# A change to a kernel

A Trainium2 kernel in Tile. Each change is traced through the code before it is run; then its result is given, and at the end why.

## The inputs

From the reference program:

~~~python
D_MODEL = 1024
BATCH = 1
SEQ = 512
DEPTH = 1
DEC_BATCH = 1
DEC_SEQ = 64
PAST_LEN = 256
CHUNK = 64
Q_BLOCK = 128
EPS = 1e-6
SSD_HEADS = 8
SSD_HEAD_DIM = 64
SSD_WIDTH = SSD_HEADS * SSD_HEAD_DIM
SSD_GROUPS = 2
D_STATE = 128
CONV_W = 4
CONV_DIM = SSD_WIDTH + 2 * SSD_GROUPS * D_STATE
MLA_HEADS = 8
QK_NOPE = 64
QK_ROPE = 32
V_HEAD = 64
Q_LORA = 256
KV_LORA = 128
MLA_WIDTH = MLA_HEADS * V_HEAD
ROPE_BASE = 10000.0
MIX_WIDTH = SSD_WIDTH + MLA_WIDTH
S_Z = SSD_WIDTH
S_XBC = S_Z + CONV_DIM
S_DT = S_XBC + SSD_HEADS
S_Q = S_DT + Q_LORA
IN_PROJ = S_Q + KV_LORA + QK_ROPE
D_FF = -(-(8 * D_MODEL) // (3 * 256)) * 256
kernel_name = "hybrid_ssd_mla_streaming_step"
~~~

The reference program's inputs, by name, type and shape:

~~~text
x_prompt: float32 [1, 512, 1024]
x_sample: float32 [1, 64, 1024]
cache_mla_ckv: float32 [1, 1, 256, 128]
cache_mla_krope: float32 [1, 1, 256, 32]
state_ssm: float32 [1, 1, 8, 64, 128]
state_conv: float32 [1, 1, 3, 1024]
w_in: float32 [1, 1024, 1960]
w_uq: float32 [1, 256, 768]
w_uk: float32 [1, 128, 8, 64]
w_uv: float32 [1, 128, 8, 64]
w_out: float32 [1, 1024, 1024]
norm_mix: float32 [1, 1024]
q_norm: float32 [1, 256]
kv_norm: float32 [1, 128]
ssd_norm: float32 [1, 512]
conv_w: float32 [1, 4, 1024]
conv_b: float32 [1, 1024]
dt_bias: float32 [1, 8]
a_log: float32 [1, 8]
d_skip: float32 [1, 8]
norm_ffn: float32 [1, 1024]
w_gate: float32 [1, 1024, 2816]
w_up: float32 [1, 1024, 2816]
w_down: float32 [1, 2816, 1024]
norm_final: float32 [1024]
~~~

## The kernel

This version passes the check below. Parts that the changes do not touch are left out, as marked.

~~~python
from contextlib import ExitStack
import numpy as np
import concourse.bacc as bacc
import concourse.bass as bass
import concourse.tile as tile
from concourse import mybir
from concourse.bass_utils import run_bass_kernel_spmd
from concourse._compat import with_exitstack
F32 = mybir.dt.float32
F32R = mybir.dt.float32r
AF = mybir.ActivationFunctionType
ALU = mybir.AluOpType
AX = mybir.AxisListType.X
PSUM = bass.MemoryType.PSUM
DRAM = bass.MemoryType.DRAM
P = 128
D = 1024
KT = D // P
TP, TS = 512, 64
T = TP + TS
TH = T // 2
PAST = 256
NKEY = T + PAST
H = 8
LQ, LKV = 256, 128
NOPE, ROPE, HD = 64, 32, 64
DFF = 2816
FT = DFF // P
FH = FT // 2
EPS = 1e-6
SCALE = (NOPE + ROPE) ** -0.5
UPW = 3 + TP + 3 + TS
LAST = 18
C_NM, C_NF, C_NL, C_QN, C_KN, C_SN = 0, 8, 16, 24, 26, 27
C_CW, C_CB, C_DS, C_DB, C_AL, C_N = 31, 63, 71, 75, 83, 91
WT_XBC, WT_Z = 0, 8
SM_M = 48
ORDER_CONV = "c3 c6 D c0 c2 U K R c4 c1 c5 c7 Q"
ORDER_SSD = "z0 a4 e4 b4 a0 z2 z1 s4 e0 a1 e1 z3 b0 P g4 s0 a2 g0 b1 s1 v0 v1 e2 a3 e3 g1 p0 b2 q00 k00 k01 q01 p1 k11 s2 b3 s3 g3 g2 k10 q10"
ORDER_ATT = "q11 N S03 y0 y1 y2 S01 S02 S00 S04 S13 y3 T00 X t0 S12 S11 T02 T01 F0 S14 p2 q20 V0 k20 k21 q21 S23 S10 W0 p3 T11 S24 S22 q30 F2 T12 T10 S21 k30 q31 k31 F3 S20 t1 V1 W1 S33 S32 T20 S30 t2 T21 T22 S34 V2 W2 T32 S31 F4 F5 F7 T31 T30 t3 F6 W3 V3"
ORDER_FFN = "O0 O1 Q0 G0 O2 x0 O3 Q1 Q3 O5 x1 Q2 O4 Q4 O6 x2 O7 Q5 x3 Q7 Q6"
@with_exitstack
def hybrid_layer_kernel(ctx: ExitStack, tc: tile.TileContext, a, o):
    nc = tc.nc
    pe, act, dve, pool, sp = nc.tensor, nc.scalar, nc.vector, nc.gpsimd, nc.sync
    def open_pool(name, **kw):
        p = tc.tile_pool(name=name, reuse_waits="tile", **kw)
        return p, p.__enter__()
    def close(p):
        p.__exit__(None, None, None)
    cst = ctx.enter_context(tc.tile_pool(name="cst", bufs=1))
    tpool = ctx.enter_context(tc.tile_pool(name="tpool", bufs=7))
    wpool = ctx.enter_context(tc.tile_pool(name="wpool", bufs=8))
    midp = ctx.enter_context(tc.tile_pool(name="midp", bufs=1))
    cpool = ctx.enter_context(tc.tile_pool(name="cpool", bufs=5))
    a_, apool = open_pool("apool", bufs=4)
    y_, ypool = open_pool("ypool", bufs=4, side="right")
    dpool = ctx.enter_context(tc.tile_pool(name="dpool", bufs=1, space=DRAM))
    psA_, psA = open_pool("psA", bufs=2, space=PSUM)
    def slot(pl, tag, name, **kw):
        return pl.tile([P, 2, T], F32, tag=tag, name=name, **kw)
    def tmp(name, w=T):
        return tpool.tile([P, UPW], F32, tag="t", name=name)[:, :w]
    def halves(ap):
        return ap.rearrange("p (a b) -> p a b", a=2)
    par = cst.tile([P, C_N], F32, name="par")
    act.dma_start(par, a["par"])
    act.preload_act_table_set("natural_log_exp_and_others")
    ident = cst.tile([P, P], F32, name="ident")
    upper = cst.tile([P, P], F32, name="upper")
    ones = cst.tile([P, P], F32, name="ones")
    pool.memset(ones, 1.0)
    epsb = cst.tile([P, 1], F32, name="epsb")
    pool.memset(epsb, EPS)
    nepsb = cst.tile([P, 1], F32, name="nepsb")
    pool.memset(nepsb, -0.5 * EPS)
    def col(c):
        return par[:, c : c + 1]
    wout, win = [wpool], [wpool]
    def wslot(wp, name, dt=F32):
        return wp.tile([P, 1024], dt, tag="w", name=name)
    def split_weights(raw, name, wp=None):
        n = raw.shape[1]
        hi, lo = (wslot(wp or wout[0], f"{z}_{name}", F32R)[:, :n] for z in ("wh", "wl"))
        act.copy(hi, raw)
        dve.tensor_tensor(lo, raw, hi.bitcast(F32), ALU.subtract)
        return hi, lo
    def weights(src, n, name):
        raw = wslot(win[0], f"wr_{name}")
        sp.dma_start(raw[:, :n], src)
        return split_weights(raw[:, :n], name)
    def product(ps, terms, n, start=True, stop=True, m=P):
        last = len(terms) - 1
        for k, ((whi, wlo), (xhi, xlo)) in enumerate(terms):
            for i, (w, x) in enumerate(((whi, xhi), (whi, xlo), (wlo, xhi))):
                for hf in range(2):
                    pe.matmul(
                        ps[:m, hf, :n], w, x[:, hf * n : (hf + 1) * n],
                        start=start and k == 0 and i == 0, stop=stop and k == last and i == 2,
                    )
    def wk(w, k, m=P):
        return tuple(z[:, k * m : (k + 1) * m] for z in w)
    def hilo(s):
        r = s.bitcast(F32R)
        return r[:, 0], r[:, 1]
    def split_scaled(s, src, g):
        act.activation(s.bitcast(F32R)[:, 0], src, AF.Copy if g is None else AF.Identity, scale=1.0 if g is None else g)
        if g is None:
            dve.tensor_tensor(s.bitcast(F32R)[:, 1], src, s[:, 0], ALU.subtract)
        else:
            dve.scalar_tensor_tensor(s.bitcast(F32R)[:, 1], src, g, s[:, 0], ALU.mult, ALU.subtract)
    def sum_squares(ssq, src, first):
        if first:
            act.activation(ssq, src, AF.Square)
        else:
            q = tmp("sq", src.shape[1])
            act.activation(q, src, AF.Square)
            dve.tensor_tensor(ssq, ssq, q, ALU.add)
    def mm_tile(name):
        return psA.tile([P, 2, 512], F32, tag="mm", name=name)
    def channel_sums(ssq, ps):
        for hf in range(2):
            pe.matmul(ps[:, hf, :TH], ones, ssq[:, hf * TH : (hf + 1) * TH], start=True, stop=True)
        return ps
    def norm_steps(R, src, n, view=lambda z: z, eps=True):
        w = R.shape[1] if len(R.shape) == 2 else T
        y0, nv, u = (view(tmp(f"nr_{z}", w)) for z in "yvu")
        def first():
            act.activation(y0, src, AF.Ln, scale=1.0 / n, bias=epsb if eps else 0.0)
            dve.tensor_scalar(nv, src, -0.5 / n, -0.5 * EPS if eps else 0.0, ALU.mult, ALU.add)
            act.activation(y0, y0, AF.Exp, scale=-0.5)
            act.activation(u, y0, AF.Square)
        def second():
            dve.tensor_tensor(u, u, nv, ALU.mult)
            dve.scalar_tensor_tensor(R, u, 1.5, y0, ALU.add, ALU.mult)
        return first, second, nv
    def norm_half(R, src, n, view=lambda z: z):
        first, second, nv = norm_steps(R, src, n, view)
        first()
        second()
        return nv
    def norm_factor(R, ps, n):
        norm_half(halves(R), ps[:, :, :TH], n, halves)
    NF = 3
# ... lines 145 to 148 left out
    R1 = cst.tile([P, T], F32, name="R1")
    R1h = halves(R1)
    pss = [psS.tile([P, 2, 512], F32, name=f"ps_first{i}") for i in range(2)] + [mm_tile("ps_first2")]
# ... lines 152 to 154 left out
    xsd, bc, sz = (midp.tile([P, 4, T], F32, tag=z, name=z) for z in ("xsd", "bc", "sz"))
    xrs = []
    for k in range(KT):
# ... lines 158 to 160 left out
        wr = st.tile([P, NF * P], F32, tag="raw", name=f"wr_first{k}", bufs=KT)
        wh = st.tile([P, NF * P], F32R, tag="hi", name=f"wh_first{k}")
        wl = st.tile([P, NF * P], F32R, tag="lo", name=f"wl_first{k}")
# ... lines 164 to 177 left out
    ckv = ckp.tile([P, 2, NKEY], F32R, name="ckv")
    krall = ckp.tile([ROPE, NKEY], F32, name="krall")
    qk_, qkp = open_pool("qkp", bufs=1, side="right")
    qk_bufs = [
        (qkp.tile([100, 2, T], F32, name=f"qs{i}"), qkp.tile([100, 2, NKEY], F32, name=f"ks{i}")) for i in range(2)
# ... lines 183 to 209 left out
    def small_ps(tag, name):
        return psb.tile([P, 512], F32, tag=tag, name=name)
    def norm_ps():
        return psb.tile([P, 2, 512], F32, tag="nm", name="ps_norm", bufs=1)
    def steps(order, **do):
        for z in order.split():
            do[z[0]](*(int(i) for i in z[1:]))
    def in_tile(t, m=P):
        w = weights(a["w_in"][t][:, : KT * m], KT * m, f"in{t}")
        ps = mm_tile(f"ps_in{t}")
        product(ps, [(wk(w, k, m), xs[k]) for k in range(KT)], TH, m=m)
        return ps[:m, :, :TH]
    k1, k2, kr1, kr2, kt, qt0, qt1 = (
        rotp.tile([P, T], F32, name=z) for z in ("k1", "k2", "kr1", "kr2", "kt", "qt0", "qt1")
    )
    wsm = rotp.tile([P, KT, SM_M], F32, name="w_small")
# ... lines 226 to 257 left out
    NCH = 5
    NC8 = NCH * H
    g1 = lambda name, w=NC8: ckp.tile([P, w], F32, name=name)
    ch = lambda z: z.rearrange("p (c h) -> p c h", h=H)
    dt, e, s1, qq, acc = g1("dt"), g1("sp_e"), g1("sp_s"), g1("sp_q"), g1("sp_a")
    ea, dA, cum, ncum = g1("ea", H), g1("dA"), g1("cum"), g1("ncum")
    cumT = ckp.tile([NC8, P], F32, name="cumT")
    cumD = dpool.tile([NC8, P], F32, name="cumD")
    def step_sizes():
        pdt = small_ps("sc", "ps_dt")
# ... lines 268 to 291 left out
    def step_sums():
        pcum = small_ps("sc", "ps_cum")
        pe.matmul(pcum[:, :NC8], upper, dA, start=True, stop=True)
        dve.tensor_copy(cum, pcum[:, :NC8])
        dve.tensor_scalar(ncum, pcum[:, :NC8], -1.0, None, ALU.mult)
    def step_rows():
        pct = small_ps("sc", "ps_cumT")
        pe.transpose(pct[:NC8, :P], cum, ident)
        dve.tensor_copy(cumT, pct[:NC8, :P])
        pool.dma_start(cumD, cumT)
    hcw = cst.tile([P, 40], F32, name="hcw")
    dve.tensor_scalar(hcw, par[:, C_CW : C_CW + 40], 0.5, None, ALU.mult)
    hist = cst.tile([P, 8, 3], F32, name="hist")
    sp.dma_start(hist, a["state_convT"])
    nconv = cst.tile([P, 8, 6], F32, name="nconv")
    def conv_tile(t):
        ps = in_tile(WT_XBC + t)
# ... lines 309 to 326 left out
    def k_rope():
        kr = (kr1, kr2)
        c16, s16 = cs[0:16, 0], cs[0:16, 1]
        for i, (f, g, op) in enumerate(((c16, s16, ALU.subtract), (s16, c16, ALU.add))):
            dve.tensor_tensor(kr[i][0:16], k1[0:16], f, ALU.mult)
            dve.tensor_tensor(kt[0:16], k2[0:16], g, ALU.mult)
            dve.tensor_tensor(kr[i][0:16], kr[i][0:16], kt[0:16], op)
            pool.dma_start(krall[i * 16 : i * 16 + 16, :T], kr[i][0:16])
        pool.dma_start(krall[:, T:], a["cache_kropeT"])
        pool.dma_start(o["kropeT"], krall[:, :T])
# ... lines 337 to 359 left out
    def bank(tag, name):
        return (psq if tag == "sc" else psh).tile([P, 512], F32, tag=tag, name=name, bufs={"sc": 3, "pp": 3, "hm": 2}[tag])
    def product_halves(terms, n, name, evac, hfs=(0, 1)):
        for hf in hfs:
            ps = bank("hm", f"{name}_{hf}")
            cols = slice(hf * n, (hf + 1) * n)
            for k, ((whi, wlo), (xhi, xlo)) in enumerate(terms):
                for i, (w, x) in enumerate(((whi, xhi), (whi, xlo), (wlo, xhi))):
                    pe.matmul(
                        ps[:, :n], w, x[:, cols], start=k == 0 and i == 0, stop=k == len(terms) - 1 and i == 2,
                    )
            evac(ps[:, :n], cols)
    def z_tile(t):
        w = weights(a["w_in"][WT_Z + t], 1024, f"z{t}")
        zh, th = tmp(f"zh{t}"), tmp(f"zt{t}")
        def evac(ps, cols):
            dve.scalar_tensor_tensor(zh[:, cols], ps, 0.5, R1[:, cols], ALU.mult, ALU.mult)
        product_halves([(wk(w, k), xs[k]) for k in range(KT)], TH, f"ps_z{t}", evac)
        act.activation(th, zh, AF.Tanh)
        dve.scalar_tensor_tensor(sz[:, t], th, 1.0, zh, ALU.add, ALU.mult)
    ssd_, sd = open_pool("ssd", bufs=2, side="right")
    hs = sd.tile([P, 512], F32, tag="hT", name="h_s0", bufs=3)
# ... lines 382 to 384 left out
    def chunk_a(c):
        L = P if c < 4 else TS
        t0 = c * P
        tk = slice(t0, t0 + L)
        cb = sd.tile([P, H, P], F32, tag="cumb", name=f"cumb{c}")
        sp.dma_start(cb, cumD[c * H : c * H + H].unsqueeze(0).to_broadcast([P, H, P]))
        el = sd.tile([P, H], F32, tag="el", name=f"el{c}")
        act.activation(el, cb[:, :, L - 1], AF.Exp)
        ecp = sd.tile([P, 4, P], F32, tag="ecp", name=f"ecp{c}")
# ... lines 394 to 399 left out
        xdt = sd.tile([P, 512], F32, tag="xdt", name=f"xdt{c}")
# ... lines 401 to 404 left out
        pb = bank("sc", f"ps_b{c}")
# ... lines 406 to 408 left out
        bt = sd.tile([P, 256], F32, tag="bt", name=f"bt{c}")
        act.copy(bt[:L], pb[:L, :256])
        half[c] = L, tk, cb, ecp, el, xdt, pb, bt
    def chunk_e(c):
        L, tk, cb, ecp, el, xdt, pb, bt = half.pop(c)
# ... lines 414 to 417 left out
        E = sd.tile([P, H, P], F32, tag="E", name=f"E{c}")
# ... lines 419 to 421 left out
        xw = sd.tile([P, 512], F32, tag="xw", name=f"xw{c}")
# ... lines 423 to 435 left out
        py = bank("pp", f"ps_y{c}")
# ... lines 437 to 453 left out
    def chunk_s(c):
# ... lines 455 to 459 left out
        hn = sd.tile([P, 512], F32, tag="hT", name=f"h_{c}", bufs=3)
# ... lines 461 to 472 left out
    def gate(c):
        L = P if c < 4 else TS
        tk = slice(c * P, c * P + L)
        yv = xsd[:, :, tk]
        dve.tensor_tensor(yv, yv, sz[:, :, tk], ALU.mult)
        q = tmp(f"ysq{c}", 4 * L).rearrange("p (t l) -> p t l", t=4)
        act.activation(q, yv, AF.Square)
        ps = bank("pp", f"ps_g{c}")[:, :L]
        for t in range(4):
            pe.matmul(ps, ones, q[:, t], start=t == 0, stop=t == 3)
        act.copy(ssy[:, tk], ps)
    KTILES = [(i * P, P) for i in range(4)] + [(TP, TS), (T, P), (T + P, P)]
# ... lines 485 to 501 left out
        qs, ks = qk_bufs[p % 2]
# ... lines 503 to 508 left out
        def evac_q(ps, cols):
            for j in range(2):
                (dve.tensor_copy if j else act.copy)(qs[0:64, j, cols], ps[64 * j : 64 * j + 64])
        def evac_k(ps, cols):
            for j in range(2):
                act.copy(ks[0:64, j, cols], ps[64 * j : 64 * j + 64])
# ... lines 515 to 519 left out
    def table():
        act.preload_act_table_set("natural_log_exp_and_others")
# ... lines 522 to 527 left out
    def soft(p, i, scs, nk):
        n = len(scs)
        mx = ap_.tile([P, 2], F32, tag="mx", name="mx", bufs=4)
        sm = ap_.tile([P, 2], F32, tag="sm", name="sm", bufs=4)
        pr = ap_.tile([P, n, nk], F32, tag=f"pr{i}", name=f"pr_{p}_{i}", bufs=2)
# ... lines 533 to 543 left out
        qs, ks = qks[p]
# ... lines 545 to 558 left out
    SBLOCKS = ((0, 0, TS), (1, TS, P), (2, TS + P, P))
    def turn(p, b0):
        bs = ((0,), (1,), (2, 3))[b0]
        w = sum(4 - b for b in bs) * P
        pt = ap_.tile([P, 2, w], F32, tag=f"pt{bs[0]}", name=f"pt{p}_{bs[0]}")
        for j in range(2):
            pp, k = bank("pp", f"ptp{p}_{bs[0]}_{j}"), 0
            for b in bs:
                pts[p, b, j] = pt[:, j, k : k + (4 - b) * P]
                for i in range(b, 4):
                    pe.transpose(pp[:, k : k + P], prs[p, i][:, j, b * P : b * P + P], ident)
                    k += P
            (dve.tensor_copy if j else act.copy)(pt[:, j], pp[:, :w])
    def turn_s(p):
        pt = ap_.tile([P, 3 * P], F32, tag="pts", name=f"pts{p}")
        pp = bank("pp", f"ptp{p}_s")
        for b, k0, kn in SBLOCKS:
            pe.transpose(pp[:kn, b * P : b * P + P], prs[p, 4][:, 0, k0 : k0 + kn], ident)
        act.copy(pt[:TS, :P], pp[:TS, :P])
        dve.tensor_copy(pt[:, P : 3 * P], pp[:, P : 3 * P])
        pts[p, 4] = pt
    def cat(p, pv, q):
        if p not in ocs:
            ocs[p] = slot(cpool, "c", f"cat_o{p}")
        o = ocs[p]
        act.copy(o.bitcast(F32R)[:, 0, q], pv)
        dve.tensor_tensor(o.bitcast(F32R)[:, 1, q], pv, o[:, 0, q], ALU.subtract)
    def values(p):
        pv = bank("pp", f"pv{p}")
        for b in range(4):
            for j in range(2):
                h = 2 * p + j
                pe.matmul(
                    pv[64 * j : 64 * j + 64, b * P :], V[b][:, h * HD : (h + 1) * HD], pts[p, b, j],
                    start=b == 0, stop=True, skip_group_check=b > 0,
                )
        cat(p, pv, slice(0, TP))
    def values_s(p):
        pv = bank("pp", f"pvs{p}")[:, :TS]
        for b, k0, kn in SBLOCKS:
            for j in range(2):
                h = 2 * p + j
                pe.matmul(
                    pv[64 * j : 64 * j + 64], V[4 + b][:kn, h * HD : (h + 1) * HD],
                    pts[p, 4][:kn, b * P + j * TS : b * P + j * TS + TS], start=b == 0, stop=b == 2,
                )
        cat(p, pv, slice(TP, T))
    w_o, begun = {}, set()
    def out_tile(hfs, t):
        terms = []
        for hf in hfs:
            if (hf, t // 2) not in w_o:
                w_o[hf, t // 2] = weights(a["w_out"][hf, t // 2], 1024, f"out{hf}_{t}")
            w = tuple(z[:, t % 2 * 512 : t % 2 * 512 + 512] for z in w_o[hf, t // 2])
            x = cat_y if hf == 0 else [hilo(ocs[k]) for k in range(4)]
            terms += [(wk(w, k), x[k]) for k in range(4)]
        begun.add(t)
        def evac(ps, cols):
            dve.tensor_tensor(x2[t][:, cols], ps, x2[t][:, cols], ALU.add)
        product_halves(terms, TH, f"ps_o{hfs[-1]}_{t}", evac)
    cat_y, x2, x2t = [], [], []
    Ry = tmp("Ry")
    def norm_y():
        for hf in range(2):
            cols = slice(hf * TH, (hf + 1) * TH)
            norm_half(Ry[:, cols], ssy[:, cols], 512)
    def cat_tile(t):
        dve.scalar_tensor_tensor(xsd[:, t], xsd[:, t], col(C_SN + t), Ry, ALU.mult, ALU.mult)
        s = slot(ypool, "a1", f"cat_y{t}")
        split_scaled(s, xsd[:, t], None)
        cat_y.append(hilo(s))
    def load_x2():
        for i2, tag in enumerate(("bc", "sz")):
            z = midp.tile([P, 4, T], F32, tag=tag, name=f"x2_{i2}")
            sp.dma_start(z, a["xT"][:, 4 * i2 : 4 * i2 + 4])
            x2t.append(z)
            x2.extend(z[:, j] for j in range(4))
    ocs = {}
    steps(
        ORDER_ATT, g=gate, N=norm_y, y=cat_tile, X=load_x2, S=scores, T=turn, t=turn_s, V=values, W=values_s,
        F=lambda t: out_tile((0,), t), **pairs,
    )
    close(att_)
    close(qk_)
    close(ck_)
    close(a_)
    w2pool = ctx.enter_context(tc.tile_pool(name="w2pool", bufs=10, reuse_waits="tile"))
    xop = ctx.enter_context(tc.tile_pool(name="xop", bufs=1, reuse_waits="tile"))
    fz = midp.tile([P, 4, T], F32, tag="xsd", name="fz")
    ss2, ss3 = fz[:, 0], fz[:, 1]
    R2, R2h = R1, R1h
    XB11, XB21, XB22, XT1, XT3, XT2, XT4 = range(7)
    xops = {}
    def x_operands(kp):
        last = len(xops) == 3
        if last:
            close(y_)
            pl = ctx.enter_context(tc.tile_pool(name="xop_last", bufs=1, reuse_waits="tile"))
        z = (pl if last else xop).tile([P, 2, 7, TH], F32, name=f"xop{kp}")
        zr = z.bitcast(F32R)
        e, d, t13, t24 = (tmp(f"xv{kp}_{i}").rearrange("p (a b) -> p a b", a=2) for i in range(4))
        for i, v in enumerate((e, d)):
            act.activation(v, halves(x2[2 * kp + i]), AF.Identity, scale=col(C_NF + 2 * kp + i))
        dve.tensor_tensor(t13[:, 0], e[:, 1], e[:, 0], ALU.subtract)
        dve.tensor_tensor(t13[:, 1], e[:, 1], d[:, 1], ALU.subtract)
        dve.tensor_tensor(t24[:, 0], d[:, 1], t13[:, 0], ALU.subtract)
        dve.tensor_tensor(t24[:, 1], d[:, 0], t24[:, 0], ALU.subtract)
        for v, r in ((e[:, :1], XB11), (d, XB21), (t13, XT1), (t24, XT2)):
            r = slice(r, r + v.shape[1])
            act.copy(zr[:, 0, r], v)
            dve.tensor_tensor(zr[:, 1, r], v, z[:, 0, r], ALU.subtract)
        xops[kp] = zr
    def gu_weights(f):
        r1, r2, s1, s2 = (wslot((w2pool, wpool)[f > 0], f"gu{f}_{z}") for z in range(4))
        sp.dma_start(r2, a["w_gu"][f, :, 1])
        gu_dma.append(sp.dma_start(r1, a["w_gu"][f, :, 0]).ins)
        l, r = (lambda z: z[:, :512]), (lambda z: z[:, 512:])
        dve.tensor_tensor(l(s1), l(r2), r(r2), ALU.add)
        dve.tensor_tensor(l(s2), l(r2), l(r1), ALU.subtract)
        dve.tensor_tensor(r(s1), l(s1), l(r1), ALU.subtract)
        dve.tensor_tensor(r(s2), r(r1), r(s1), ALU.subtract)
        a22 = wslot(w2pool, f"gu{f}_a22", F32R)
        act.copy(l(a22), r(r2))
        out = {"A22": (l(a22), r(a22))}
        for names, w in (("A11", "A12"), r1), (("S1", "S2"), s1), (("S3", "S4"), s2):
            w = split_weights(w, f"gu{f}_{names[0]}", wp=w2pool)
            for i, n in enumerate(names):
                out[n] = tuple(z[:, 512 * i : 512 * i + 512] for z in w)
        dve.tensor_tensor(r(a22), r(r2), l(a22).bitcast(F32), ALU.subtract)
        return out
    w_gu, squared, gu_dma = {}, [], []
    def square(t):
        sum_squares(ss2, x2[t], not squared)
        squared.append(t)
    def prefetch(f):
        w_gu[f] = gu_weights(f)
    def last_out(t):
        hfs = (1,) if t in begun else (0, 1)
        if t == 6:
            with tc.issue_after(gu_dma[0]):
                out_tile(hfs, t)
        else:
            out_tile(hfs, t)
    steps(ORDER_FFN, G=prefetch, O=last_out, Q=square, x=x_operands)
    KPS = tuple(int(z[1]) for z in ORDER_FFN.split() if z[0] == "x")
    PRODUCTS = (("A11", XB11), ("A12", XB21), ("S4", XB22), ("A22", XT4), ("S1", XT1), ("S2", XT2), ("S3", XT3))
    def block_product(ps, w, i, kps=KPS, first=True, last=True, onto=False):
        n, xi = PRODUCTS[i - 1]
        for kp in kps:
            (whi, wlo), x = wk(w[n], kp), xops[kp][:, :, xi]
            for j, (p, q) in enumerate(((whi, x[:, 0]), (whi, x[:, 1]), (wlo, x[:, 0]))):
                pe.matmul(
                    ps, p, q, start=not onto and first and kp == kps[0] and j == 0,
                    stop=onto or (last and kp == kps[-1] and j == 2), skip_group_check=onto,
                )
    def fbank(tag, name):
        return bank(tag, name)[:, :TH]
    prod, Ri = {}, fz[:, 2]
    HC = [slice(hf * TH, (hf + 1) * TH) for hf in range(2)]
    def combine(i, ps, g, u):
        gl, gr, ul, ur = g[:, :TH], g[:, TH:], u[:, :TH], u[:, TH:]
        if i == 1:
            act.copy(gl, ps)
            return
        for out, other in {6: ((ul, gl),), 2: ((gl, gl),), 5: ((ur, ul),), 3: ((gr, ur),), 7: ((ur, ur), (ul, ul)), 4: ((ul, ul),)}[i]:
            dve.tensor_tensor(out, other, ps, ALU.add)
    ORDER = (1, 6, 2, 5, 3, 7, 4)
    def gu_first():
        f, w = 0, w_gu.pop(0)
        g, u = tmp(f"g{f}"), tmp(f"u{f}")
        b = [fbank(tag, f"ps_p0_{i}") for tag, i in zip(("sc", "pp", "sc", "pp", "sc", "pp", "hm"), ORDER)]
        for n, kp in enumerate(KPS[:3]):
            for ps, i in zip(b, ORDER):
                block_product(ps, w, i, [kp], n == 0, False)
        for ps, i in zip(b, ORDER):
            block_product(ps, w, i, KPS[3:], False)
            combine(i, ps, g, u)
        for hf in range(2):
            ps = fbank("hm", "ps_n2")
            pe.matmul(ps, ones, ss2[:, hf * TH : (hf + 1) * TH], start=True, stop=True)
            cols = HC[hf]
            nv = norm_half(R2[:, cols], ps, D)
            act.mul(ss3[:, cols], nv, -2.0 * D * EPS / P)
            dve.scalar_tensor_tensor(Ri[:, cols], nv, -2.0, R2[:, cols], ALU.mult, ALU.mult)
        act.preload_act_table_set("silu_and_others")
        dve.tensor_tensor(g, g, R2, ALU.mult)
        finish(f, g, u)
    def finish(f, g, u):
        act.activation(g, g, AF.Silu)
        dve.tensor_tensor(u, u, g, ALU.mult)
        s = slot(cpool, "c", f"pr{f}")
        split_scaled(s, u, None)
        prod[f] = hilo(s)
    def gu_steps(f):
        w = w_gu.pop(f) if f in w_gu else gu_weights(f)
        g, u = tmp(f"g{f}"), tmp(f"u{f}")
        gl, gr, ul, ur = g[:, :TH], g[:, TH:], u[:, :TH], u[:, TH:]
        x, y, z = fbank("sc", f"ps_x{f}"), fbank("pp", f"ps_y{f}"), fbank("pp", f"ps_z{f}")
        def m1():
            block_product(x, w, 1)
            act.copy(gl, x)
        def m6():
            block_product(x, w, 6, onto=True)
            act.copy(ul, x)
        def m7():
            block_product(z, w, 7)
            act.copy(ur, z)
        def m2():
            block_product(y, w, 2)
            dve.tensor_tensor(gl, y, gl, ALU.add)
            dve.tensor_tensor(gl, gl, R2[:, :TH], ALU.mult)
        def m5():
            block_product(x, w, 5, onto=True)
            dve.tensor_tensor(ur, x, ur, ALU.add)
        def m4():
            block_product(z, w, 4, onto=True)
            dve.tensor_tensor(ul, z, ul, ALU.add)
        def m3():
            block_product(x, w, 3, onto=True)
            dve.tensor_tensor(gr, x, R2[:, TH:], ALU.mult)
            finish(f, g, u)
        return m1, (m4, m3), (m6, m7, m2, m5)
    wout[0] = w2pool
    def down_terms(fs, t):
        w = weights(a["w_down"][t][:, fs[0] * P : (fs[-1] + 1) * P], len(fs) * P, f"d{fs[0]}_{t}")
        return [(wk(w, k), prod[f]) for k, f in enumerate(fs)]
    def down_half(ps, terms, cols, first=True, last=True):
        for k, ((whi, wlo), (xhi, xlo)) in enumerate(terms):
            for i, (w, x) in enumerate(((whi, xhi), (whi, xlo), (wlo, xhi))):
                pe.matmul(
                    ps, w, x[:, cols], start=first and k == 0 and i == 0, stop=last and k == len(terms) - 1 and i == 2,
                )
    def down(fs):
        for t in range(KT):
            terms = down_terms(fs, t)
            for hf, cols in enumerate(HC):
                ps = fbank(("hm", "sc", "pp")[(2 * t + hf) % 3], f"ps_d{fs[0]}_{t}")
                down_half(ps, terms, cols)
                if fs[0] == 0:
                    dve.tensor_tensor(x2[t][:, cols], x2[t][:, cols], Ri[:, cols], ALU.mult)
                dve.tensor_tensor(x2[t][:, cols], ps, x2[t][:, cols], ALU.add)
    CUTS = (0, 5, 10, 14, LAST, FT)
    PARTS = tuple(range(i, j) for i, j in zip(CUTS, CUTS[1:]))
    gu_first()
    late = ()
    for part in PARTS:
        for f in part:
            if f:
                first, rest, middle = gu_steps(f)
                for step in (first, *late, *middle):
                    step()
                late = rest
            if f == part[0] and f:
                for step in late:
                    step()
                late = ()
                down(prev)
        prev = part
    for step in late:
        step()
    act.preload_act_table_set("natural_log_exp_and_others")
    NL = len(prev)
    wd = [weights(a["w_dlast"][i], 1024, f"dl{i}") for i in range(NL)]
    def last_terms(t):
        return [(wk(wd[(t * NL + k) // KT], (t * NL + k) % KT), prod[f]) for k, f in enumerate(prev)]
    R3 = R1
    sql = tmp("sq_last")
    parts = [slice(0, 320), slice(320, T)]
    def lbank(tag, name, i):
        return bank(tag, name)[:, : parts[i].stop - parts[i].start]
    def add(t, i, ps):
        y = x2[t][:, parts[i]]
        dve.tensor_tensor(y, ps, y, ALU.add)
    def gain(t, i):
        y = x2[t][:, parts[i]]
        act.activation(y, y, AF.Identity, scale=col(C_NL + t))
    def outs(i, t, r, rp):
        y = x2[t][:, parts[i]]
        if t == KT - 1:
            dve.scalar_tensor_tensor(y, y, col(C_NL + t), r, ALU.mult, ALU.mult)
        elif t in POOLS[i]:
            pool.tensor_tensor(y, y, rp, ALU.mult)
        else:
            dve.tensor_tensor(y, y, r, ALU.mult)
    SENDS = ((2, sp), (3, act), (4, sp), (5, act), (0, sp), (6, act), (7, sp), (1, act))
    def send(i, t, n, q):
        q.dma_start(o["yT"][:, t : t + n, parts[i]], x2t[t // 4][:, t % 4 : t % 4 + n, parts[i]])
    POOLS = ((0, 1), (0, 1))
    ORDERS = ((0, 4, 1, 5, 2, 3, 6, 7), (0, 2, 3, 1, 4, 5, 6, 7))
    OUTS = {3: (0, 1), 4: (2, 3, 4), 5: (5, 6), 6: (7,)}
    ps = [lbank(tag, f"ps_l0_{t}", 0) for t, tag in enumerate(("hm", "hm", "sc", "pp"))]
# ... lines 850 to 872 left out
    NP = 4
    def packed(ps, x, start, stop):
        for hf in range(2):
            pe.matmul(ps[64 * hf : 64 * hf + 64, :W2], ones[:, :64], x[:, hf * W2 : (hf + 1) * W2], start=start, stop=stop)
    def done(i, r, rp):
        for k, t in enumerate(ORDERS[i]):
            yield lambda: outs(i, t, r, rp)
    with tc.manual_schedule(engines={pe.engine, dve.engine, pool.engine, act.engine}):
        pn0, pn1 = lbank("sc", "ps_n3_0", 0), bank("pp", "ps_n3_1")
        first, second, _ = norm_steps(pn0, pn0, D, eps=False)
        q = []
        sent = [set(), set()]
        def out(i, k, r, rp):
            t = ORDERS[i][k]
            outs(i, t, r, rp)
            sent[i].add(t)
            if i == 0 and t ^ 1 in sent[i]:
                send(i, t & 6, 2, sp)
# ... lines 891 to 912 left out
        first, second, _ = norm_steps(Rp, pn1[:, :W2], D, eps=False)
# ... lines 914 to 916 left out
        for _ in range(7):
# ... lines 918 to 931 left out
def _places(text):
    for z in text.split():
        a, _, b = z.partition("-")
        yield from range(int(a), int(b or a) + 1)
def issue_in_order(tc, nc):
    engines = {"PE": nc.tensor, "DVE": nc.vector, "ACT": nc.scalar, "POOL": nc.gpsimd, "SP": nc.sync}
    info = mybir.DependencyInfo(mybir.DependencyClass.NoSync, mybir.DependencyReason.DATA)
    for name, text in ISSUE.items():
        made = [i for i in nc.cur_bb.bb.instructions if i.engine == engines[name].engine]
        order = list(_places(text))
        for a, b in zip(order, order[1:]):
            tc.add_manual_dep(made[b], made[a].name, info, reason="issue order")
ISSUE = {
# ... lines 945 to 955 left out
1105-1108 1074 1229-1237 1119-1120 1238 1241 1239-1240 1242-1252 1157 1111-1114 1109-1110 1253-1264 1158 1176
1265-1276 1115-1118 1159-1161 1177-1179 1162-1175 1277-1285 1289-1290 1180-1183 1188-1189 1184-1187 1205-1206
1190-1192 1227 1193-1198 1291-1297 1199-1201 1228 1202-1204 1286-1288 1207-1223 1318-1319 1224-1226 1298-1317
1330-1333 1342-1343 1348-1355 1344-1347 1320-1329 1334-1341 1356-1463 1572 1464-1499 1575 1500-1523 1581-1582
1524-1554 1573-1574 1555-1558 1560-1571 1559 1583 1578-1580 1599-1601 1620 1584-1586 1605-1607 1626 1576-1577
1596-1598 1590-1592 1611-1613 1632-1634 1621 1587-1589 1608-1610 1602-1604 1623-1624 1593-1595 1614-1616 1635-1637
1629-1631 1617-1619 1638 1627-1628 1647 1622 1641-1643 1658 1656 1653-1655 1648 1625 1644 1659 1639-1640 1649-1651
1645-1646 1660-1669 1657 1682 1652 1694-1705 1683-1693 1670-1681 1730-1741 1706-1710 1718-1729 1711-1717 1754-1765
1742-1753 1766-1777 1790-1801 1778-1789 1802-1825 1850 1862-1873 1838-1839 1826-1837 1840-1849 1851-1861 1874-1909
1922-1932 1910-1921 1934 1946-1957 1933 1935-1945 1958-1969 1982-1993 1970-1981 1994-2030 2042-2065 2093-2094
2031-2041 2095-2096 2078-2091 2097-2106 2066-2077 2108-2114 2107 2092 2115-2117 2123-2137 2118-2122 2138
""",
    "DVE": """
48 1 0 2-4 7 5-6 10 9 8 11 13 12 15 14 16-17 19 30 18 20 23 22 49 21 24 58 25 85 26-29 31-33 35 67 36 34 106 37 68-69
# ... lines 970 to 977 left out
302-303 300 296 309 306 326 362 304 327 312-313 308 328 363 323 310 305 301 311 314 322 329 367 324 330 364 320 315
365 336 325 337 321 331 333 366 341 340 338 332 334 346 345 342 335 339 344 349 352 358 343 350 377 359 347 351 368
353 360 354 361 356 355 348 357 369-373 376 374 390 375 382 378 383-384 389 379 385-387 380 397 405 381 388 391 394
393 398 395 392 399 401 420 396 402-403 400 406 404 408 407 462 412 409-410 417 464 414 418 416 413 421 411 423 422
419 424-425 428 426-427 415 431 429 432-433 430 463 434 438 436 435 437 442 465 439 443 441 440 466 444 451 446 467
452 468 453 447 454-455 469 473 456 475 477 448 457 474 478 476 458 472 488 470 479 481 445 489-490 449 492 480 471
495 491 538 450 485 459 493 487 460 494 482 500 507 503 486 505 461 497 508 504 506 502 510 496 501 518 509 483
519-520 570 521 484 548 515 555 511 522-523 517 524 516 545 526 512 498 537 525 527 513 499 542 528-529 514 532 565
547 573 563 533 560 552 543 557 562 577 530 540 558 539 568 579 550 534 541 531 580 575 553 544 549 535 578 546 551
567 572 554 588 556 584 589-590 559 581 561 591 564
""",
    "ACT": """
0-5 8 6-7 11 10 9 13 12 16 14-15 19 17-18 21 20 24 23 40 22 44 25-26 52 27-31 56 32-36 50 48 41 49 60 42-43 45-46 51
# ... lines 991 to 994 left out
176 167 190 177 192 173 178-179 193 188 195 194 182 196 183 200 191 184 197 208 185 199 227 201-202 213 215-216 203
217-218 209 205 219 234 198 206 204 211 220 214 207 233 221 240-241 223 228 243-244 242 226 271 222 224 229 235 231
230 225 272 237-239 236 245 251 246 252 248 278 247 255 254 249-250 232 257-259 256 261 253 262-264 268-270 260
265-267 273-276 284 277 280-282 285 293 287 283 279 286 288 291 289 302 290 292 294-296 330 298 300 297 301 303-304
299 305-307 309-310 308 312 331 311 316-317 313 315 314 318 332 319 333 320 322 321 337-338 323-325 334 336 335 326
339 327 341 340 346 344 347 345 348-350 328 355-356 329 353-354 357 359 358 342-343 364 362 365-366 363 367-368 351
375 352 376 371 360 372 369 361 370 377-380 373 381-386 390 374 391 387 389 392 388 394 393 399 397 400 395 398 401
396 402-403 408-409 406 404 407 405 410-412 417-418 413 415-416 414 419-421 428-429 422 424-425 423 430-432 426
433-439 443 427 444 440 442 445 441 447 446 452 450 453 448 451 454 449 455-456 461-462 457 459-460 458 463-465
472-473 466 468 467 469 474-477 470 478 471 479-483 487-488 484 486 489 485 491 490 496 494 497 492 495 498 493
499-500 505-506 501 503-504 502 507-509 516-517 510 512 511 513 518-521 514 522 515 523-527 531-532 528 530 533 529
535 534 540 538 541 536 539 542 537 543-544 552-553 547 545 548 546 554-555 549-551 556
""",
    "POOL": """
0-3 7 18 28 4 8 5 9 6 10 26-27 11 29 12-17 20-22 19 23-25 31 30 32-42 53 55 57 59 54 56 58 60 43-52 61-73
""",
    "SP": """
11-14 16 15 18 17 19-20 22 21 25 24 39 23 37 26 40 33 38 41-43 34 44 32 45 81 46-48 57 64 79 59 58 56 62 61 65 63 60
# ... lines 1013 to 1015 left out
def _tables():
    inv = (1.0 / (10000.0 ** (np.arange(0, ROPE, 2, dtype=np.float32) / np.float32(ROPE)))).astype(np.float32)
    pos = np.concatenate([np.arange(TP), PAST + np.arange(TS)]).astype(np.float32)
    ang = (pos[None, :] * inv[:, None]).astype(np.float32)
    cs = np.stack([np.cos(ang), np.sin(ang)], axis=1).astype(np.float32)
    return np.tile(cs, (H, 1, 1))
def _layout(v):
    c = np.ascontiguousarray
    f = lambda n: np.asarray(v[n])
    ins = {}
# ... lines 1026 to 1029 left out
    def tile_k(cols):
        m = cols.shape[1]
        r = np.zeros((P, KT * P), cols.dtype)
        r[:, : KT * m] = cols.reshape(KT, P, m).transpose(1, 0, 2).reshape(P, KT * m)
        return r
# ... lines 1035 to 1038 left out
    first = [w[:, k0 : k0 + LKV]] + [w[:, q0 + P * i : q0 + P * i + P] for i in range(2)]
    ins["w_first"] = c(np.concatenate(first, axis=1).reshape(KT, P, 3 * P).transpose(1, 0, 2))
    ins["w_small"] = c(sm.reshape(KT, P, SM_M).transpose(1, 0, 2))
    blocks = [w[:, x0 + P * i : x0 + P * i + P] for i in range(8)]
# ... lines 1043 to 1050 left out
    r1 = wq[..., NOPE : NOPE + 16].reshape(2, P, P)
    r2 = wq[..., NOPE + 16 :].reshape(2, P, P)
    ins["w_uqr"] = c(np.concatenate([r1[0], r1[1], r2[0], r2[1]], axis=1))
    ins["w_uv"] = c(f("w_uv")[0].reshape(LKV, H * HD))
    ins["w_out"] = c(f("w_out")[0].reshape(2, 4, P, 4, 2, P).transpose(0, 3, 2, 4, 1, 5).reshape(2, 4, P, 1024))
    g = f("w_gate")[0].reshape(KT, P, FT, P).transpose(2, 1, 0, 3)
    u = f("w_up")[0].reshape(KT, P, FT, P).transpose(2, 1, 0, 3)
    eo = lambda z: np.concatenate([z[:, :, 0::2].reshape(FT, P, 512), z[:, :, 1::2].reshape(FT, P, 512)], axis=2)
    ins["w_gu"] = c(np.stack([eo(g), eo(u)], axis=2))
    dl = f("w_down")[0].reshape(FT, P, KT, P)[LAST:]
    ins["w_dlast"] = c(dl.transpose(2, 0, 1, 3).reshape(FT - LAST, KT, P, P).transpose(0, 2, 1, 3).reshape(FT - LAST, P, KT * P))
    ins["w_down"] = c(f("w_down")[0].reshape(FT, P, KT, P)[:LAST].transpose(2, 1, 0, 3).reshape(KT, P, LAST * P))
    ins["cache_ckvT"] = c(f("cache_mla_ckv")[0, 0].T)
    ins["cache_kropeT"] = c(f("cache_mla_krope")[0, 0].T)
    ins["state_ssmT"] = c(f("state_ssm")[0, 0].reshape(H * HD, P).T)
    ins["state_convT"] = c(f("state_conv")[0, 0].T.reshape(8, P, 3).transpose(1, 0, 2))
    chan = lambda z: z.reshape(-1, P).T
    ins["par"] = c(np.concatenate([
        chan(f("norm_mix")[0]), chan(f("norm_ffn")[0]), chan(f("norm_final")), chan(f("q_norm")[0]),
        chan(f("kv_norm")[0]), chan(f("ssd_norm")[0]),
        f("conv_w")[0].T.reshape(8, P, 4).transpose(1, 0, 2).reshape(P, 32),
        chan(f("conv_b")[0]), chan(np.repeat(f("d_skip")[0], HD)),
        np.tile(f("dt_bias")[0], (P, 1)), np.tile(f("a_log")[0], (P, 1)),
# ... lines 1074 to 1078 left out
_OUTS = {
    "yT": (P, KT, T), "ckvT": (LKV, T), "kropeT": (ROPE, T), "ssm_pT": (P, 512), "ssm_sT": (P, 512), "convT": (P, 8, 6),
}
def kernel(**inputs):
    ins = _layout(inputs)
    nc = bacc.Bacc("TRN2", target_bir_lowering=False, num_devices=1)
    a = {n: nc.dram_tensor(f"in_{n}", z.shape, mybir.dt.from_np(z.dtype), kind="ExternalInput").ap() for n, z in ins.items()}
    o = {n: nc.dram_tensor(f"out_{n}", s, F32, kind="ExternalOutput").ap() for n, s in _OUTS.items()}
# ... lines 1087 to 1093 left out
    return tuple(np.ascontiguousarray(z) for z in (
        y[None, :TP], y[None, TP:],
        g["ckvT"].T[None, None, :TP], g["kropeT"].T[None, None, :TP], ssm(g["ssm_pT"]), conv[None, None, :3],
        g["ckvT"].T[None, None, TP:], g["kropeT"].T[None, None, TP:], ssm(g["ssm_sT"]), conv[None, None, 3:],
    ))
~~~

## The check

Each version is built for the chip and then run in the instruction-level simulator with its race detector on. The run must end, and the outputs must be finite and agree with the reference within bounds. A version can fail by a data race, a semaphore race, a deadlock, NaN or inf, wrong values, a read of memory that it has not written, or a refusal by the build. The simulator fills memory that was never written with NaN and refuses most reads of bytes that still belong to an earlier tile. Tile gives a tile its slot at its first write; tiles of one tag take their slots in the order in which the code first writes them, while other ready work may be reordered; a deadlock over slots is found when the kernel is built.

## Change 1, to the kernel above

~~~diff
--- before.py
+++ after.py
@@ -31,6 +31,7 @@
 SCALE = (NOPE + ROPE) ** -0.5
 UPW = 3 + TP + 3 + TS
 LAST = 18
+BLOCKS = tuple(range(2, LAST + 1, 4))
 C_NM, C_NF, C_NL, C_QN, C_KN, C_SN = 0, 8, 16, 24, 26, 27
 C_CW, C_CB, C_DS, C_DB, C_AL, C_N = 31, 63, 71, 75, 83, 91
 WT_XBC, WT_Z = 0, 8
@@ -642,7 +643,7 @@
     close(qk_)
     close(ck_)
     close(a_)
-    w2pool = ctx.enter_context(tc.tile_pool(name="w2pool", bufs=10, reuse_waits="tile"))
+    w2pool = ctx.enter_context(tc.tile_pool(name="w2pool", bufs=8, reuse_waits="tile"))
     xop = ctx.enter_context(tc.tile_pool(name="xop", bufs=1, reuse_waits="tile"))
     fz = midp.tile([P, 4, T], F32, tag="xsd", name="fz")
     ss2, ss3 = fz[:, 0], fz[:, 1]
@@ -669,24 +670,27 @@
             dve.tensor_tensor(zr[:, 1, r], v, z[:, 0, r], ALU.subtract)
         xops[kp] = zr
     def gu_weights(f):
-        r1, r2, s1, s2 = (wslot((w2pool, wpool)[f > 0], f"gu{f}_{z}") for z in range(4))
-        sp.dma_start(r2, a["w_gu"][f, :, 1])
-        gu_dma.append(sp.dma_start(r1, a["w_gu"][f, :, 0]).ins)
+        return block_weights(a["w_gu"][f], f"gu{f}", (w2pool, wpool)[f > 0])
+    def block_weights(src, name, wp):
+        r1, r2, s1, s2 = (wslot(wp, f"{name}_{z}") for z in range(4))
+        sp.dma_start(r2, src[:, 1])
+        gu_dma.append(sp.dma_start(r1, src[:, 0]).ins)
         l, r = (lambda z: z[:, :512]), (lambda z: z[:, 512:])
         dve.tensor_tensor(l(s1), l(r2), r(r2), ALU.add)
         dve.tensor_tensor(l(s2), l(r2), l(r1), ALU.subtract)
         dve.tensor_tensor(r(s1), l(s1), l(r1), ALU.subtract)
         dve.tensor_tensor(r(s2), r(r1), r(s1), ALU.subtract)
-        a22 = wslot(w2pool, f"gu{f}_a22", F32R)
+        a22 = wslot(w2pool, f"{name}_a22", F32R)
         act.copy(l(a22), r(r2))
         out = {"A22": (l(a22), r(a22))}
         for names, w in (("A11", "A12"), r1), (("S1", "S2"), s1), (("S3", "S4"), s2):
-            w = split_weights(w, f"gu{f}_{names[0]}", wp=w2pool)
+            w = split_weights(w, f"{name}_{names[0]}", wp=w2pool)
             for i, n in enumerate(names):
                 out[n] = tuple(z[:, 512 * i : 512 * i + 512] for z in w)
         dve.tensor_tensor(r(a22), r(r2), l(a22).bitcast(F32), ALU.subtract)
         return out
     w_gu, squared, gu_dma = {}, [], []
+    held, blocks, ones_ = {}, [], [None]
     def square(t):
         sum_squares(ss2, x2[t], not squared)
         squared.append(t)
@@ -746,6 +750,8 @@
     def finish(f, g, u):
         act.activation(g, g, AF.Silu)
         dve.tensor_tensor(u, u, g, ALU.mult)
+        if BLOCKS[0] <= f < LAST:
+            return paired(f, u)
         s = slot(cpool, "c", f"pr{f}")
         split_scaled(s, u, None)
         prod[f] = hilo(s)
@@ -779,6 +785,84 @@
             finish(f, g, u)
         return m1, (m4, m3), (m6, m7, m2, m5)
     wout[0] = w2pool
+    def paired(f, u):
+        held[f] = u
+        k = (f - BLOCKS[0]) % 4
+        if k % 2 == 0:
+            return
+        e, d = halves(held.pop(f - 1)), halves(held.pop(f))
+        t13, t24 = (halves(tmp(f"pv{f}_{i}")) for i in range(2))
+        dve.tensor_tensor(t13[:, 0], e[:, 1], e[:, 0], ALU.subtract)
+        dve.tensor_tensor(t13[:, 1], e[:, 1], d[:, 1], ALU.subtract)
+        dve.tensor_tensor(t24[:, 0], d[:, 1], t13[:, 0], ALU.subtract)
+        dve.tensor_tensor(t24[:, 1], d[:, 0], t24[:, 0], ALU.subtract)
+        if k == 1:
+            ones_[0] = slot(c2pool, "c2", f"pb{f}")
+        q = {}
+        for v, pl, names in (
+            (e[:, :1], None, (XB11,)), (d, c2pool if k == 3 else cpool, (XB21, XB22)), (t13, cpool, (XT1, XT3)), (t24, cpool, (XT2, XT4)),
+        ):
+            if pl is None:
+                s = ones_[0][:, :, k // 2 * TH : k // 2 * TH + TH]
+            else:
+                s = slot(pl, "c2" if pl is c2pool else "c", f"pb{f}_{names[0]}")
+            z, zr = (y.rearrange("p a (b n) -> p a b n", n=TH) for y in (s, s.bitcast(F32R)))
+            act.copy(zr[:, 0], v)
+            dve.tensor_tensor(zr[:, 1], v, z[:, 0], ALU.subtract)
+            for i, n in enumerate(names):
+                q[n] = zr[:, :, i]
+        blocks.append(q)
+    def down_steps(fs, w, h, p):
+        t = 4 * h + 2 * p
+        qs = blocks[(fs[0] - BLOCKS[0]) // 2 :][:2]
+        x, y, z = fbank("hm", f"ps_dx{fs[0]}_{t}"), fbank("sc", f"ps_dy{fs[0]}_{t}"), fbank("pp", f"ps_dz{fs[0]}_{t}")
+        A, B, C = (tmp(f"d{i}{fs[0]}_{t}") for i in "abc")
+        def sums(ps, i, onto=False):
+            n, xi = PRODUCTS[i - 1]
+            for k, q in enumerate(qs):
+                whi, wlo = wk(w[n], 2 * p + k)
+                o = q[xi]
+                for j, (l, r) in enumerate(((whi, o[:, 0]), (whi, o[:, 1]), (wlo, o[:, 0]))):
+                    pe.matmul(
+                        ps, l, r, start=not onto and k == 0 and j == 0, stop=onto or (k == 1 and j == 2), skip_group_check=onto,
+                    )
+        def add_to(t, v):
+            pool.dma_start(x2[t], v, accum_op=ALU.add)
+        def m1():
+            sums(x, 1)
+            act.copy(A[:, :TH], x)
+        def m6():
+            sums(x, 6, True)
+            act.copy(B[:, :TH], x)
+        def m7():
+            sums(z, 7)
+            act.copy(C[:, TH:], z)
+        def m2():
+            sums(y, 2)
+            dve.tensor_tensor(A[:, :TH], y, A[:, :TH], ALU.add)
+        def m5():
+            sums(x, 5, True)
+            act.copy(B[:, TH:], x)
+            add_to(t + 1, B)
+        def m4():
+            sums(z, 4, True)
+            act.copy(C[:, :TH], z)
+            add_to(t + 1, C)
+        def m3():
+            sums(x, 3, True)
+            act.copy(A[:, TH:], x)
+            add_to(t, A)
+        return m1, (m4, m3), (m6, m7, m2, m5)
+    def down_blocks(fs, late):
+        k = (fs[0] - BLOCKS[0]) // 4
+        for h in range(2):
+            w = block_weights(a["w_dblock"][k, h], f"db{fs[0]}_{h}", wpool)
+            for p in range(2):
+                first, rest, middle = down_steps(fs, w, h, p)
+                for step in (first, *late, *middle):
+                    step()
+                late = rest
+        return late
     def down_terms(fs, t):
         w = weights(a["w_down"][t][:, fs[0] * P : (fs[-1] + 1) * P], len(fs) * P, f"d{fs[0]}_{t}")
         return [(wk(w, k), prod[f]) for k, f in enumerate(fs)]
@@ -797,7 +881,8 @@
                 if fs[0] == 0:
                     dve.tensor_tensor(x2[t][:, cols], x2[t][:, cols], Ri[:, cols], ALU.mult)
                 dve.tensor_tensor(x2[t][:, cols], ps, x2[t][:, cols], ALU.add)
-    CUTS = (0, 5, 10, 14, LAST, FT)
+    c2pool = ctx.enter_context(tc.tile_pool(name="c2pool", bufs=2, reuse_waits="tile"))
+    CUTS = (0, *BLOCKS, FT)
     PARTS = tuple(range(i, j) for i, j in zip(CUTS, CUTS[1:]))
     gu_first()
     late = ()
@@ -809,10 +894,13 @@
                     step()
                 late = rest
             if f == part[0] and f:
-                for step in late:
-                    step()
-                late = ()
-                down(prev)
+                if prev[0]:
+                    late = down_blocks(prev, late)
+                else:
+                    for step in late:
+                        step()
+                    late = ()
+                    down(prev)
         prev = part
     for step in late:
         step()
@@ -956,14 +1044,7 @@
 1105-1108 1074 1229-1237 1119-1120 1238 1241 1239-1240 1242-1252 1157 1111-1114 1109-1110 1253-1264 1158 1176
 1265-1276 1115-1118 1159-1161 1177-1179 1162-1175 1277-1285 1289-1290 1180-1183 1188-1189 1184-1187 1205-1206
 1190-1192 1227 1193-1198 1291-1297 1199-1201 1228 1202-1204 1286-1288 1207-1223 1318-1319 1224-1226 1298-1317
-1330-1333 1342-1343 1348-1355 1344-1347 1320-1329 1334-1341 1356-1463 1572 1464-1499 1575 1500-1523 1581-1582
-1524-1554 1573-1574 1555-1558 1560-1571 1559 1583 1578-1580 1599-1601 1620 1584-1586 1605-1607 1626 1576-1577
-1596-1598 1590-1592 1611-1613 1632-1634 1621 1587-1589 1608-1610 1602-1604 1623-1624 1593-1595 1614-1616 1635-1637
-1629-1631 1617-1619 1638 1627-1628 1647 1622 1641-1643 1658 1656 1653-1655 1648 1625 1644 1659 1639-1640 1649-1651
-1645-1646 1660-1669 1657 1682 1652 1694-1705 1683-1693 1670-1681 1730-1741 1706-1710 1718-1729 1711-1717 1754-1765
-1742-1753 1766-1777 1790-1801 1778-1789 1802-1825 1850 1862-1873 1838-1839 1826-1837 1840-1849 1851-1861 1874-1909
-1922-1932 1910-1921 1934 1946-1957 1933 1935-1945 1958-1969 1982-1993 1970-1981 1994-2030 2042-2065 2093-2094
-2031-2041 2095-2096 2078-2091 2097-2106 2066-2077 2108-2114 2107 2092 2115-2117 2123-2137 2118-2122 2138
+1330-1333 1342-1343 1348-1355 1344-1347 1320-1329 1334-1341 1356-1558 1560-1571 1559
 """,
     "DVE": """
 48 1 0 2-4 7 5-6 10 9 8 11 13 12 15 14 16-17 19 30 18 20 23 22 49 21 24 58 25 85 26-29 31-33 35 67 36 34 106 37 68-69
@@ -978,13 +1059,8 @@
 302-303 300 296 309 306 326 362 304 327 312-313 308 328 363 323 310 305 301 311 314 322 329 367 324 330 364 320 315
 365 336 325 337 321 331 333 366 341 340 338 332 334 346 345 342 335 339 344 349 352 358 343 350 377 359 347 351 368
 353 360 354 361 356 355 348 357 369-373 376 374 390 375 382 378 383-384 389 379 385-387 380 397 405 381 388 391 394
-393 398 395 392 399 401 420 396 402-403 400 406 404 408 407 462 412 409-410 417 464 414 418 416 413 421 411 423 422
-419 424-425 428 426-427 415 431 429 432-433 430 463 434 438 436 435 437 442 465 439 443 441 440 466 444 451 446 467
-452 468 453 447 454-455 469 473 456 475 477 448 457 474 478 476 458 472 488 470 479 481 445 489-490 449 492 480 471
-495 491 538 450 485 459 493 487 460 494 482 500 507 503 486 505 461 497 508 504 506 502 510 496 501 518 509 483
-519-520 570 521 484 548 515 555 511 522-523 517 524 516 545 526 512 498 537 525 527 513 499 542 528-529 514 532 565
-547 573 563 533 560 552 543 557 562 577 530 540 558 539 568 579 550 534 541 531 580 575 553 544 549 535 578 546 551
-567 572 554 588 556 584 589-590 559 581 561 591 564
+393 398 395 392 399 401 420 396 402-403 400 406 404 408 407 412 409-410 417 414 418 416 413 421 411 423 422 419
+424-425 428 426-427 415 431 429 432-433 430 434 438 436 435 437 442 439 443 441 440
 """,
     "ACT": """
 0-5 8 6-7 11 10 9 13 12 16 14-15 19 17-18 21 20 24 23 40 22 44 25-26 52 27-31 56 32-36 50 48 41 49 60 42-43 45-46 51
@@ -995,18 +1071,11 @@
 176 167 190 177 192 173 178-179 193 188 195 194 182 196 183 200 191 184 197 208 185 199 227 201-202 213 215-216 203
 217-218 209 205 219 234 198 206 204 211 220 214 207 233 221 240-241 223 228 243-244 242 226 271 222 224 229 235 231
 230 225 272 237-239 236 245 251 246 252 248 278 247 255 254 249-250 232 257-259 256 261 253 262-264 268-270 260
-265-267 273-276 284 277 280-282 285 293 287 283 279 286 288 291 289 302 290 292 294-296 330 298 300 297 301 303-304
-299 305-307 309-310 308 312 331 311 316-317 313 315 314 318 332 319 333 320 322 321 337-338 323-325 334 336 335 326
-339 327 341 340 346 344 347 345 348-350 328 355-356 329 353-354 357 359 358 342-343 364 362 365-366 363 367-368 351
-375 352 376 371 360 372 369 361 370 377-380 373 381-386 390 374 391 387 389 392 388 394 393 399 397 400 395 398 401
-396 402-403 408-409 406 404 407 405 410-412 417-418 413 415-416 414 419-421 428-429 422 424-425 423 430-432 426
-433-439 443 427 444 440 442 445 441 447 446 452 450 453 448 451 454 449 455-456 461-462 457 459-460 458 463-465
-472-473 466 468 467 469 474-477 470 478 471 479-483 487-488 484 486 489 485 491 490 496 494 497 492 495 498 493
-499-500 505-506 501 503-504 502 507-509 516-517 510 512 511 513 518-521 514 522 515 523-527 531-532 528 530 533 529
-535 534 540 538 541 536 539 542 537 543-544 552-553 547 545 548 546 554-555 549-551 556
+265-267 273-276 284 277 280-282 285 293 287 283 279 286 288 291 289 302 290 292 294-296 298 300 297 301 303-304 299
+305-307 309-310 308 312 311 316-317 313 315 314
 """,
     "POOL": """
-0-3 7 18 28 4 8 5 9 6 10 26-27 11 29 12-17 20-22 19 23-25 31 30 32-42 53 55 57 59 54 56 58 60 43-52 61-73
+0-3 7 18 28 4 8 5 9 6 10 26-27 11 29 12-17 20-22 19 23-25 31 30 32-42 53 55 57 59 54 56 58 60 43-52 61-68
 """,
     "SP": """
 11-14 16 15 18 17 19-20 22 21 25 24 39 23 37 26 40 33 38 41-43 34 44 32 45 81 46-48 57 64 79 59 58 56 62 61 65 63 60
@@ -1059,7 +1128,9 @@
     ins["w_gu"] = c(np.stack([eo(g), eo(u)], axis=2))
     dl = f("w_down")[0].reshape(FT, P, KT, P)[LAST:]
     ins["w_dlast"] = c(dl.transpose(2, 0, 1, 3).reshape(FT - LAST, KT, P, P).transpose(0, 2, 1, 3).reshape(FT - LAST, P, KT * P))
-    ins["w_down"] = c(f("w_down")[0].reshape(FT, P, KT, P)[:LAST].transpose(2, 1, 0, 3).reshape(KT, P, LAST * P))
+    db = f("w_down")[0].reshape(FT, P, KT, P)[BLOCKS[0] : LAST].reshape(-1, 2, 2, P, 2, 2, 2, P)
+    ins["w_dblock"] = c(db.transpose(0, 4, 3, 6, 2, 5, 1, 7).reshape(len(BLOCKS) - 1, 2, P, 2, 1024))
+    ins["w_down"] = c(f("w_down")[0].reshape(FT, P, KT, P)[: BLOCKS[0]].transpose(2, 1, 0, 3).reshape(KT, P, BLOCKS[0] * P))
     ins["cache_ckvT"] = c(f("cache_mla_ckv")[0, 0].T)
     ins["cache_kropeT"] = c(f("cache_mla_krope")[0, 0].T)
     ins["state_ssmT"] = c(f("state_ssm")[0, 0].reshape(H * HD, P).T)
~~~

### Trace

1. Hunks in order.
 - `BLOCKS` = (2, 6, 10, 14, 18).
 - `w2pool` drops from 10 to 8 slots of 4096 bytes.
 - `gu_weights` becomes `block_weights`; `held`, `blocks` and `ones_` are added.
 - `finish` sends f = 2..17 to `paired`.
 - `paired`, `down_steps` and `down_blocks` are new: tags "t", "c", "c2", banks "hm", "sc", "pp", and accumulating DMAs into `x2`.
 - `c2pool` has 2 slots of 4608 bytes; `CUTS` = (0, 2, 6, 10, 14, 18, 22).
 - The loop calls `down_blocks` when `prev[0]` is not 0.
 - The PE, DVE, ACT and POOL issue lists are cut; `w_dblock` is added and `w_down` shrinks to two f tiles.

2. Can f = 0's weights fit in 8 slots? With f = 0 the pool is `w2pool`, and 11 tiles are first written: r2, r1, s1, s2, a22, then hi and lo of A11, S1, S3. At the lo of S3 the live ones are r2, s2, a22, hi/lo A11, hi/lo S1 and hi S3: eight. A slot must therefore come from r2, whose last reader is `dve.tensor_tensor(r(a22), r(r2), ...)`, coded after the lo of S3. The manual DVE order decides.

3. A first assumption that index 443 ends `gu_first` puts x0's 377 (t24) ahead of 375 (t13), against their data order, so it is wrong. PE indices 1572 on come in triples, which are `gu_first`'s, so the kept lists end with ORDER_FFN. Backwards from 443: Q6 443, Q7 442, x3 434-441, Q5 433, O7 431-432, x2 423-430, O6 420-422, Q4 419, O4 417-418, Q2 416, x1 408-415, O5 405-407, Q3 404, Q1 403, O3 401-402, x0 393-400, O2 390-392, G0 382-389. The early positions of 390, 405 and 420, each a weight split, agree.

4. Thus the lo of S3 is 388 and the a22 remainder is 389. The list reads `383-384 389 379 385-387 380 397 405 381 388`: 389 comes before 388. r2 is free early, r1 after 386, s1 after 387, which serves the 9th, 10th and 11th tiles. On ACT, G0 is 280-283, listed `280-282 285 293 287 283`; 283 (hi S3) needs the slots of r2 and r1, freed by 389 and 386, which precede 397, the DVE reader of 287. No cycle.

5. Later f: raws come from `wpool`, seven tiles from `w2pool`. When f+1 begins, f still holds a22 and the S3/S4 pair for `(m4, m3)`. Five new tiles fit: a22, A11, S1. `first` of f+1 needs only A11; then the late steps release three slots for S3. `down_blocks` follows the same pattern for h = 0 and h = 1, since `middle` needs S3 only after `late`. Slow, yet it advances.

6. Loop trips. f = 2: `prev` = (0, 1), late is run, `finish(2)` holds u2, and `down((0, 1))` multiplies by `Ri`. f = 4: late of 3 makes `paired(3)`. f = 6: late of 5 makes `paired(5)`, then `down_blocks((2..5))` takes `blocks[0:2]`. f = 18: late of 17 closes the last pair, `blocks[6:8]`. `finish(18)` goes to `prod`, and the last part 18..21 still meets `w_dlast`.

7. "c" slots: five. A block takes d, t13, t24 at k = 1 and t13, t24 at k = 3: exactly five. pr18 is first written inside `down_blocks((14..17))` with all five held. Does a down step wait for pr18? None reads it; t13's slots free after the last `m5`, so the split merely waits while other ready ACT and DVE work proceeds. "c2" holds ones and d, two of two, and the next ones tile comes at `paired(7)`, called after the previous block's late steps.

8. "t" slots: seven. At `paired(5)`: u4, u5, g6, two sums, five live. Inside `down_blocks`: u6 held plus at most A, B, C of two steps, seven; the older three leave by DMAs that need nothing newer. u18 waiting in step 7 gives the same seven.

9. Algebra. x holds m1, then m1+m6, then +m5, then +m3. A = [m1+m2 | m1+m6+m5+m3], B = [m1+m6 | m1+m6+m5], C = [m7+m4 | m7]. Row t gets A, row t+1 gets B+C, the same sums `combine` forms. All 576 columns of A, B, C are written before their DMA. Bank order matches: `sums(x, 6, True)` follows the copy of x, with start false onto set bits.

10. Layout. The reshape axes are block, k, parity of f, P, h, p, parity of t, out; the transpose gives 1024 = parity f × p × k × 128. `wk(w[n], 2 * p + k)` and `src[:, 0]` for even t agree, with t = 4h+2p. In `paired`, e is even f and d odd, with the same four subtractions as `x_operands`; XB11 lies in the k//2 half of the ones tile, and q[n] is [P, 2, 288].

11. Accumulating DMA: the Trainium skill's DMA page ties accumulate to the GpSimd queue, which `pool.dma_start` uses, SBUF to SBUF. It also warns that an accumulate beside another write of the same bytes loses data unless the earlier semaphore is awaited. B and C both go to `x2[t+1]`. Both name `x2[t]` as output, so Tile's write-after-write tracking puts a wait between them, and between them and the final `add`.

12. Space near the end, per partition: tpool 16352, wpool 32768, midp 27648, cpool 23040, w2pool 32768, xop 64512, c2pool 9216, printed cst about 4736: 211040. The Trainium skill's SBUF page gives about 208 KiB, 212992. About 2 KiB is left; growth is 1024. Unprinted constants could use it, and they cannot be summed.

13. Issue lists: new instructions come after ORDER_FFN, so kept PE, DVE and ACT indices keep their meaning; POOL 61-68 stays ascending. SP's list is unchanged and partly unprinted. `gu_dma[0]` is still f = 0's load.

14. Weighing: slots, sums, layout and banks close. The riskiest new access is the pair of accumulates into `x2[t+1]`, closed by Tile's tracking of `pool.dma_start(x2[t], v, accum_op=ALU.add)`; the tightest slot count is closed by 389 before 388. The remaining doubt is the small space margin. The forecast is a pass.

Verdict before the run: it passes the check (chance of passing: 75 in 100).

### Result

The version passed the check.

## Why change 1 passed

A near version deadlocked:

~~~text
DeadlockException: Deadlock detected!
Tile wh_gu1_A11_3339 (needed by I-3341, InstTensorCopy from kernel.py::86) is waiting for a slot of tag 'w' of pool 'w2pool' (bufs=8); all of that tag's slots are held by gu0_a22_2888, gu1_a22_3337, wh_gu0_A11_2890, wh_gu0_S1_2894, wh_gu0_S3_2898, wl_gu0_A11_2891, wl_gu0_S1_2895, wl_gu0_S3_2899.
If the tiles on a line above must be live at the same time, raise bufs= for their tag or give some of them another tag.
  line 1166, in kernel: with tile.TileContext(nc, schedule_with_timeline_sim=True) as tc:
~~~

From that version to this one (the hunks that bear on the fault; 2 others are left out):

~~~diff
--- before.py
+++ after.py
@@ -1079,7 +1072,6 @@
 217-218 209 205 219 234 198 206 204 211 220 214 207 233 221 240-241 223 228 243-244 242 226 271 222 224 229 235 231
 230 225 272 237-239 236 245 251 246 252 248 278 247 255 254 249-250 232 257-259 256 261 253 262-264 268-270 260
-265-267 273-276 284 277 280-282 285 293 287 283 279 286 288 291 289 302 290 292 294-296 330 298 300 297 301 303-304
-299 305-307 309-310 308 312 331 311 316-317 313 315 314 318 332 319 333 320 322 321 337-338 323-325 334 336 335 326
-339 327 341 340 346 344-345 328-329 342-343
+265-267 273-276 284 277 280-282 285 293 287 283 279 286 288 291 289 302 290 292 294-296 298 300 297 301 303-304 299
+305-307 309-310 308 312 311 316-317 313 315 314
 """,
     "POOL": """
~~~

The easiest place to break is the handover from f = 0 to f = 1 in `w2pool` at `bufs=8`. f = 0 keeps seven tiles (a22 and the hi/lo of A11, S1, S3). gu1's a22 takes the eighth slot. The message lists exactly these eight, with `wh_gu1_A11` waiting.

Each of the seven is read by the products of the last kp in `gu_first`, which need x3's operands. The passing ACT list goes no higher than 317, the end of ORDER_FFN; counting back from it by the code puts x3 at 310-315. `gu_first` is 318-329, so 330 is gu1's a22 copy and 331 its A11 hi copy.

The near version's ACT list reads `308 312 331 311 316-317 313 315 314 318`. So 331 had to issue before 311 and before x3 copies 313-315, while its slot could be freed only after products that need them. That is the cycle; the indices are counted from the code, as the message prints none.

The passing version ends ACT at `308 312 311 316-317 313 315 314`, so no list entry ties gu1's writes ahead of x3. In the original kernel the same 331 stood in the list, but `bufs=10` left a ninth and tenth slot.

That a slot is given at first write comes from the stated check, and the message shows the eight slots held; that a tile keeps its slot until its last reader is done is how Tile releases it, which neither text states.

On a chip. No chip run of this version is shown, and a pass in the simulator leaves that open.

The trace in hindsight. The forecast was right. Steps 3 and 4 decided part of it: the index count and 389 before 388 show that f = 0's own eleven tiles pass through eight slots. The reasons are incomplete: step 5 treats later f, where three tiles remain, and leaves out f = 0 to f = 1, where seven remain and the near version deadlocked. Step 3 notes that the kept lists end with ORDER_FFN, and step 13 that new instructions come after it, but neither notes that this removes 331 from before 311. Steps 12 and 13 leaned on unprinted constants and SP lines. The pass settles the space doubt of step 12 and, for the simulator, the accumulate order of step 11.

To carry over. When a pool loses slots while a hand-written issue order stays, count the tiles live at each handover between weight sets, and check whether a listed first write precedes work that must run before a slot is freed.
